# A change to a kernel

A Trainium2 kernel in raw Bass. Each change is traced through the code before it is run; then its result is given, and at the end why.

## The inputs

From the reference program:

~~~python
D_MODEL = 1024
BATCH = 1
SEQ = 256
DEPTH = 2
N_BRANCH = 4
BRANCH_WIDTH = 256
Q_BLOCK = 128
EPS = 1e-6
NEG_BIG = -1e30
DSA_HEADS = 4
DSA_HEAD_DIM = 64
DSA_Q_LATENT = 128
DSA_KV_LATENT = 128
IDX_HEADS = 8
IDX_DIM = 32
TOPK_MAX = 256
RWKV_HEADS = 4
RWKV_HEAD_DIM = 64
RWKV_LORA_W = 64
RWKV_LORA_A = 64
RWKV_LORA_G = 128
RWKV_GN_EPS = 64e-5
MLSTM_HEADS = 4
MLSTM_QK_DIM = 32
MLSTM_V_DIM = 64
MLSTM_CHUNK = 64
CONV_WIDTH = 4
GATE_SOFTCAP = 15.0
FOX_HEADS = 4
FOX_HEAD_DIM = 64
D_FF_DENSE = 2816
N_EXPERTS = 8
TOP_K_EXPERTS = 2
D_FF_EXPERT = 3584
N_DENSE_LAYERS = (DEPTH + 1) // 2
N_MOE_LAYERS = DEPTH // 2
DSA_SPLITS = (DSA_Q_LATENT, DSA_KV_LATENT, IDX_DIM, IDX_HEADS)
RWKV_WIDTH = RWKV_HEADS * RWKV_HEAD_DIM
RWKV_SPLITS = (RWKV_WIDTH, RWKV_WIDTH, RWKV_WIDTH, RWKV_LORA_W, RWKV_LORA_A, RWKV_LORA_G)
FOX_SPLITS = (FOX_HEADS * FOX_HEAD_DIM,) * 3 + (FOX_HEADS,)
GATE_SPLITS = (D_MODEL,) * N_BRANCH
D_IN = sum(GROUP_SPLITS)
~~~

The reference program's inputs, by name, type and shape:

~~~text
x: float32 [1, 256, 1024]
norm_mix_g: float32 [2, 1024]
w_in: float32 [2, 1024, 6964]
dsa_g_cq: float32 [2, 128]
dsa_g_ckv: float32 [2, 128]
dsa_g_kidx: float32 [2, 32]
dsa_w_uq: float32 [2, 128, 4, 128]
dsa_w_qidx: float32 [2, 128, 8, 32]
dsa_w_uv: float32 [2, 4, 128, 64]
rwkv_mu: float32 [2, 1024]
rwkv_w0: float32 [2, 256]
rwkv_w_up: float32 [2, 64, 256]
rwkv_a0: float32 [2, 256]
rwkv_a_up: float32 [2, 64, 256]
rwkv_g_up: float32 [2, 128, 256]
rwkv_k_k: float32 [2, 256]
rwkv_k_a: float32 [2, 256]
rwkv_r_k: float32 [2, 4, 64]
rwkv_ln_g: float32 [2, 256]
rwkv_ln_b: float32 [2, 256]
mlstm_conv_w: float32 [2, 4, 256]
mlstm_conv_b: float32 [2, 256]
mlstm_b_i: float32 [2, 4]
mlstm_b_f: float32 [2, 4]
mlstm_norm_g: float32 [2, 256]
fox_b_f: float32 [2, 4]
w_branch: float32 [2, 4, 256, 1024]
w_out: float32 [2, 1024, 1024]
norm_ffn_g: float32 [2, 1024]
ffn_w1: float32 [1, 1024, 2816]
ffn_w3: float32 [1, 1024, 2816]
ffn_w2: float32 [1, 2816, 1024]
moe_router: float32 [1, 1024, 8]
moe_w1: float32 [1, 8, 1024, 3584]
moe_w3: float32 [1, 8, 1024, 3584]
moe_w2: float32 [1, 8, 3584, 1024]
final_norm_g: float32 [1024]
~~~

## The kernel

This version passes the check below. Parts that the changes do not touch are left out, as marked.

~~~python
import numpy as np
import concourse.bass as bass
import concourse.mybir as mybir
F32 = mybir.dt.float32
F32R = mybir.dt.float32r
ALU = mybir.AluOpType
ACT = mybir.ActivationFunctionType
AX = mybir.AxisListType
P = 128
D = 1024
T = 256
TT = T // P
# ... lines 13 to 34 left out
for _b, _n in enumerate(BRANCH_ORDER):
    for _h in range(2):
        GROUPS[f"gate{_b}{_h}"] = [(Z_GATE + _n * D + _h * 512, 512, 0)]
# ... lines 38 to 46 left out
def _episodes():
    eps, alt = [], 0
    own = {
        "ds_tr": [("dT", 4), ("dTk", 5)],
        "ds_q": [("dQ0", 6), ("dQ1", 7), ("dQi", 4)],
        "ds_dot0": [("dD0_%d" % b, 4 + b) for b in range(4)],
        "ds_dot1": [("dD1_%d" % b, 4 + b) for b in range(4)],
        "ml_D": [("mD0", 4), ("mD1", 5), ("mD2", 6)],
        "ml_qk": [("mQ%d" % h, 4 + h) for h in range(4)],
        "fx_L": [("fL%d" % i, 4 + i) for i in range(4)],
        "fx_T": [("fT%d" % i, 4 + i) for i in range(3)],
        "fx_O": [("fO", 7)],
        "ml_T": [("mT%d" % i, 4 + i) for i in range(3)],
        "ml_N": [("mN", 7)],
        "ml_Y": [("mY", 4)],
        "ds_L": [("dL%d" % i, 4 + i) for i in range(4)],
        "ds_T": [("dP%d" % i, 4 + i) for i in range(3)],
        "ds_O": [("dO0", 7), ("dO1", 4)],
        "ds_Y": [("dY", 5)],
        "rw_lora": [("rKK", 7), ("rW", 4), ("rA", 5), ("rG", 6)],
        "rw_tr": [("rtV", 4), ("rtA", 5), ("rtB", 6), ("rtK", 7), ("rBon", 4)],
        "rw_prod": [("rLT%d" % h, 4 + (1 + h) % 4) for h in range(4)] + [("rKT%d" % h, 4 + (1 + h) % 4) for h in range(4)],
        "rw_x0": [("rX0_0", 4), ("rX0_1", 5)],
        "rw_app": [("rLkV", 4), ("rXA0", 5), ("rXA1", 6)],
        "rw_state": [("rRp", 7), ("rP0", 4), ("rP1", 5), ("rG0", 6), ("rG1", 7), ("rS2", 4), ("rS3", 5)],
        "rw_Y": [("rY", 6)],
        "rw_gn": [("rMean", 7), ("rVar", 4)],
    }
    for j in range(1, 6):
        own["rw_m%d" % j] = [(f"rZ{j}_0", 4), (f"rZ{j}_1", 5), (f"rX{j}_0", 6), (f"rT{j}_0", 7), (f"rX{j}_1", 4), (f"rT{j}_1", 5)]
    own["rw_m5"] = [e for e in own["rw_m5"] if e[0][:2] != "rX"]
    for s in SCHEDULE:
        if s in ("norm_mix", "norm_ffn", "mrg_tr"):
            eps += [(f"{s}{b}", b) for b in range(4)]
        elif s in GROUPS or s.startswith("out"):
            eps += [(s + "a", alt), (s + "b", alt + 1)]
            alt = 2 - alt
        elif s.startswith("br"):
            for h in range(2):
                eps += [(f"{s}{h}a", alt), (f"{s}{h}b", alt + 1)]
                alt = 2 - alt
        else:
            eps += own.get(s, [])
    return eps
EPISODES = _episodes()
EP_BANK = dict(EPISODES)
EP_IN_BANK = [[n for n, b in EPISODES if b == k] for k in range(8)]
EP_NO = {n: EP_IN_BANK[b].index(n) for n, b in EPISODES}
PIECE = 2048
MIX_PIECES = sum(2 if (s in GROUPS or s.startswith("out")) else 1 if s.startswith("br") else 0 for s in SCHEDULE)
DENSE_BLOCKS = FF_DENSE // P
DENSE_GROUPS = -(-DENSE_BLOCKS // 4)
DENSE_PIECES = 4 * DENSE_GROUPS + DENSE_BLOCKS // 2
EXP_GROUPS = FF_EXPERT // 512
EXP_BLOCKS = FF_EXPERT // P
EXP_PIECES = 4 * EXP_GROUPS + EXP_BLOCKS // 2
# ... lines 103 to 112 stand in the diff
THIRDS = HOLD // 32
PLACE_HOLDS = [HOLD if wide else P // 2 for wide in WIDE]
PLACE_MOST = [min(T, 2 * T // max(r, 1)) for r in PLACE_RANK]
OVER_PLACE = list(range(EXPERTS)) + [p for p in range(EXPERTS) if PLACE_MOST[p] > PLACE_HOLDS[p] + HOLD]
OVER_FROM = PLACE_HOLDS + [PLACE_HOLDS[p] + HOLD for p in OVER_PLACE[EXPERTS:]]
# ... lines 118 to 131 stand in the diff
for _l in range(LAYERS):
    for _s in SCHEDULE:
        if _s in SPLIT_GROUPS:
            FIRST_OF[_l, _s] = len(HIGH_SLOT)
            HIGH_SLOT += [0, 1]
        elif _s.startswith("br"):
            FIRST_OF[_l, _s] = len(HIGH_SLOT)
            HIGH_SLOT += [None]
    if _l == 0:
        HIGH_SLOT += [n % HIGH_DENSE for n in range(DENSE_PIECES)]
for _h in HIGH_SLOT:
    SPLIT_NO.append((SPLIT_NO[-1] if SPLIT_NO else 0) + (_h is not None))
SPLIT_LATER = {"gate31": "mrg_tr"}
def next_split(l, s):
    i = SPLIT_GROUPS.index(s) + 1
    if i < len(SPLIT_GROUPS):
        return FIRST_OF[l, SPLIT_GROUPS[i]]
    return FIRST_DENSE if l == 0 else None
def _columns(spec):
    at, out = 0, {}
    for name, n in spec:
        out[name] = (at, n)
        at += n
    return out, at
CONST, N_CONST = _columns([("ident", 128), ("pair_ones", 128), ("pair_mean", 128), ("negtri", 128), ("masks", 256),
                           ("level", 768), ("ident64", 64), ("reset", 256), ("ones", 256), ("before", 128),
                           ("iota", 256), ("pick", 8), ("key", 8), ("place_rank", 8), ("holds", 8), ("over_from", OVERS), ("eps", 1), ("gn_eps", 1), ("one", 1), ("is_f", 1), ("is_i", 1)])
SMALL, N_SMALL = _columns([("w_uq", 512), ("w_qidx", 256), ("w_uv", 256), ("wa_up", 256), ("g_up", 256), ("router", 64),
                           ("g_mix", 8), ("g_ffn", 8), ("mu", 8), ("w0", 2), ("a0", 2), ("k_k", 2), ("k_a", 2), ("r_k", 2),
                           ("ln_g", 2), ("ln_b", 2), ("conv_w", 8), ("conv_b", 2), ("gate_b", 1)])
ROW, N_ROW = _columns([("g_cq", 128), ("g_ckv", 128), ("g_kidx", 32), ("ml_g", 256)])
def constants():
    c = np.zeros((P, N_CONST), np.float32)
    i, j = np.arange(P)[:, None], np.arange(P)[None, :]
    def put(name, value):
        at, n = CONST[name]
        c[:, at:at + n] = value
    put("ident", i == j)
    put("pair_ones", i // 64 == j // 64)
    put("pair_mean", (i // 64 == j // 64) / 64.0)
    put("negtri", np.where(j <= i, 0.0, NEG))
    chunk = i // 64 == j // 64
    put("masks", np.concatenate([(i < j) & chunk, (i <= j) & chunk], 1))
    put("level", np.concatenate([(i < j) & (i // 2 ** (n + 1) == j // 2 ** (n + 1)) & (i // 2 ** n != j // 2 ** n)
                                 for n in range(6)], 1))
    put("ident64", (i % 64) == np.arange(64)[None, :])
    put("reset", (np.arange(256) % 64 != 0)[None, :])
    put("ones", 1.0)
    put("before", i < j)
    put("iota", np.arange(256)[None, :])
    for h in range(4):
        c[[h, 32 + h], CONST["pick"][0] + h] = 1.0
        c[64 + h, CONST["pick"][0] + 4 + h] = 1.0
    put("key", np.where(np.arange(8) == 0, 1e6, -np.arange(8.0))[None, :])
    put("place_rank", np.array(PLACE_RANK, np.float32)[None, :])
    put("holds", np.array(PLACE_HOLDS, np.float32)[None, :])
    put("over_from", np.array(OVER_FROM, np.float32)[None, :])
    put("eps", EPS)
    put("gn_eps", GN_EPS)
    put("one", 1.0)
    put("is_f", i >= 32)
    put("is_i", i < 32)
    return c
def build(nc, x_in, stream, small_in, row_in, const_in, final_in, out):
    sems = {}
    def sem(name):
        if name not in sems:
            sems[name] = nc.alloc_semaphore(name)
        return sems[name]
    def sb(name, shape):
        return nc.alloc_sbuf_tensor(name, shape, F32)
    x = sb("resid", [P, TT, D])
    xn = sb("xn", [P, TT, D])
    small = sb("smalls", [P, N_SMALL])
    row = sb("rows", [P, N_ROW])
    stat = sb("stat", [P, 144])
    over_i = nc.alloc_sbuf_tensor("over_i", [P, 1], mybir.dt.int32)
    place_i = nc.alloc_sbuf_tensor("place_i", [P, EXPERTS + OVERS], mybir.dt.int32)
    slab_at = -(-nc.sbuf_base // 32) * 32
    SLAB = (nc.sbuf_top - slab_at) // 32 * 8
    nc.alloc_sbuf_tensor("slab", [P, SLAB], F32)
    placed = [0]
    def place(name, shape, dtype):
        n = int(np.prod(shape[1:]))
        t = nc.alloc_sbuf_tensor_at(name, shape, dtype, offset=slab_at + 4 * placed[0])
        placed[0] += -(-n // 8) * 8
        assert placed[0] <= SLAB, (name, placed[0], SLAB)
        return t
    def both(name, shape):
        at = placed[0]
        plain = place(name, shape, F32)
# ... lines 223 to 228 stand in the diff
    placed_hT = placed[0]
    hT_h = place("hT_h", [P, KC, T], F32R)
    hT_l = place("hT_l", [P, KC, T], F32R)
    arena_at = placed[0]
    ARENA = SLAB - arena_at
    arena, arena_r = both("arena", [P, ARENA])
    placed[0] = placed_hT
    hT = place("hT", [P, KC, T], F32)
    placed[0] = arena_at
    high_dense = place("high_dense", [P, HIGH_DENSE - HIGH_MIX, PIECE], F32R)
    denseT_h = place("denseT_h", [P, DENSE_BLOCKS, T], F32R)
# ... lines 240 to 265 stand in the diff
        at, n = CONST[name]
        return const_r[:, at:at + n].bitcast(F32) if name in ROUNDED else const[:, at:at + n]
    def exact(name):
        at, n = CONST[name]
        return const_r[:, at:at + n]
    def s_(l, name):
        at, n = SMALL[name]
        return small[:, at:at + n]
    def r_(l, name):
        at, n = ROW[name]
        return row[:, at:at + n]
    top = [0]
    def area(*shape):
        n = int(np.prod(shape))
        a = arena[:, top[0]:top[0] + n]
        top[0] += n
        assert top[0] <= ARENA, top[0]
        if len(shape) == 2:
            a = a.rearrange("p (a b) -> p a b", a=shape[0])
        if len(shape) == 3:
            a = a.rearrange("p (a b c) -> p a b c", a=shape[0], b=shape[1])
        if len(shape) == 4:
            a = a.rearrange("p (a b c d) -> p a b c d", a=shape[0], b=shape[1], c=shape[2])
        return a
    yT = area(4, 2, T)
    gates = area(2, TT, D)
    Zr = area(8, T + 1)
    shared = top[0]
    z_lat = area(TT, 512)
    z_mvo = area(TT, 512)
    z_idx = area(TT, 40)
    conv_in = area(2, T + 3)
    conv = area(2, T)
    conv_s = area(2, T)
    g_pre, g_tmp, g_exp, g_cum, g_pos, g_key = (area(T) for _ in range(6))
    g_pos_h, g_key_h, g_pos_l, g_key_l = (arena_r[:, top[0] - n * T:top[0] - n * T + T] for n in (6, 4, 2, 1))
    foxq, foxk = area(2, T), area(2, T)
    probs = area(TT, 4, T)
    probsT = area(12, P)
    relu = area(8, T)
    mlP = relu.rearrange("p a b -> p (a b)").rearrange("p (a b c) -> p a b c", a=TT, b=4)
    lat_n = area(TT, 2, P)
    lat_sq = area(TT, 2, P)
    ki4 = area(TT, 4, 32)
    ki_sq = area(TT, 32)
    latT = area(2, T)
    kiT = area(T)
    dsq = area(4, T)
    qiT = area(2, T)
    score_r = arena_r[:, top[0]:top[0] + TT * T].rearrange("p (a b) -> p a b", a=TT)
    score = area(TT, T)
    best = area(TT, 8)
    dsO = relu[:, 0:4, :]
    cell = area(TT, 256)
    cell_sq = lat_sq.rearrange("p a b c -> p a (b c)")
    osig = conv_s
# ... lines 322 to 350 left out
    yexp = area(D)
    rank = area(TT, EXPERTS + 1)
    took = area(TT, EXPERTS + 1)
    weight = area(TT, EXPERTS + 1)
    rtmp = area(TT, 64)
    over = area(8)
    of_expert = area(8, EXPERTS)
    of_place = area(8, EXPERTS + OVERS + 1)
    sits = area(EXPERTS, EXPERTS)
    placing = yexp[:, 0:512].rearrange("p (q a e) -> p q a e", q=8, a=EXPERTS)
    outranks = yexp[:, 512:512 + EXPERTS * EXPERTS].rearrange("p (a e) -> p a e", a=EXPERTS)
    key, ranked = over[:, 0:8], rtmp[:, 0, 0:8]
    assert top[0] <= ARENA - D
    final_g = arena[:, ARENA - D:ARENA]
    def bank2(name, n=T):
        return pb[EP_BANK[name]][:, :].rearrange("p (a b) -> p a b", a=512 // n)
    def bank(name):
        return pb[EP_BANK[name]]
    def full(eng, l, name):
        b = EP_BANK[name]
        eng.wait_ge(sem(f"bank{b}_full"), l * len(EP_IN_BANK[b]) + EP_NO[name] + 1)
    def drained(eng, l, name):
        b = EP_BANK[name]
        eng.wait_ge(sem(f"bank{b}_free"), l * len(EP_IN_BANK[b]) + EP_NO[name] + 1)
    def freed(name):
        return sem(f"bank{EP_BANK[name]}_free")
    def begin(eng, l, name):
        b = EP_BANK[name]
        before = l * len(EP_IN_BANK[b]) + EP_NO[name]
        if before:
            eng.wait_ge(sem(f"bank{b}_free"), before)
    def filled(name):
        return sem(f"bank{EP_BANK[name]}_full")
    HEADS = [(h, h // 2, slice(64 * (h % 2), 64 * (h % 2) + 64)) for h in range(4)]
    def tsl(tt):
        return slice(tt * P, tt * P + P)
    ctx_block = nc.Block()
    block = ctx_block.__enter__()
    @block.sync
    def _(sp):
        sp.dma_start(x[:, :, :], x_in.rearrange("b (t p) d -> p (b t) d", p=P)).then_inc(sem("x_in"), 16)
        sp.dma_start(const[:, :], const_in).then_inc(sem("const_in"), 16)
        def load(n, before, i=None, step=0):
            src = stream[n] if i is None else stream[bass.ds(i * step + n, 1)].rearrange("a p n -> (a p) n")
            if before is not None:
                sp.wait_ge(sem("piece_used"), before + 1 if i is None else i * step + (before + 1))
            sp.dma_start(raw(n), src).then_inc(piece_in(n), 16)
        load(0, None)
        sp.dma_start(small[:, :], small_in[0]).then_inc(sem("small0_in"), 16)
        load(1, None)
        sp.dma_start(row[:, :], row_in[0:1, :].broadcast_to([P, N_ROW])).then_inc(sem("row0_in"), 16)
        for n in range(2, RING):
            load(n, None)
        rounds = FIRST_EXPERT // RING - 1
        with sp.Fori(0, rounds) as i:
            for s in range(RING):
# ... lines 407 to 428 stand in the diff
            sp.wait_ge(sem("main_down"), EXPERTS)
# ... lines 430 to 437 stand in the diff
        sp.wait_ge(sem("out_stored"), 16 * TT)
    @block.tensor
    def _(pe):
        mm = nc.tensor.matmul
        pend = [0]
        ident = c_("ident")
        def smm(o, lhsT, rhs, start, stop):
            ins = mm(o, lhsT, rhs, start=start, stop=stop)
            if pend[0]:
                ins.then_inc(sem("piece_used"), pend[0])
                pend[0] = 0
            return ins
        def arrived(n, e=None):
            uses = 16 * RING_USES[n]
            pe.wait_ge(piece_in(n), uses if e is None else e * (16 * EXP_PIECES // RING_OVER) + uses)
        def is_split(n):
            pe.wait_ge(sem("split_lo"), SPLIT_NO[n])
        def parts(o, lhs, rhs, first, last):
            (lh, ll), (rh, rl) = lhs, rhs
            a = smm(o, lh, rh, first, False)
            smm(o, lh, rl, False, False)
            return a, smm(o, ll, rh, False, last)
        def wparts(n, k, width, cols):
            return tuple(w.rearrange("p (k n) -> p k n", n=width)[:, k, cols] for w in (high(n), low(n)))
        def hparts(k, cols=slice(0, T)):
            return hT_h[:, k, cols], hT_l[:, k, cols]
        def fm_part(o, n0, kk, at, width, first=True, last=True):
            is_split(n0 + kk)
            for k in range(4):
                _, ins = parts(o, wparts(n0 + kk, k, 512, slice(at, at + width)), hparts(4 * kk + k),
                               first and kk == 0 and k == 0, last and kk == 1 and k == 3)
            return ins
        def tm_part(o, n0, kk, tt, at=0, width=512, first=True, last=True):
            is_split(n0 + kk)
            for k in range(4):
                _, ins = parts(o, hparts(4 * kk + k, tsl(tt)), wparts(n0 + kk, k, 512, slice(at, at + width)),
                               first and kk == 0 and k == 0, last and kk == 1 and k == 3)
            return ins
        quarters = {}
        def quarter(l, step):
            q = quarters.get((l, step), 0)
            quarters[l, step] = q + 1
            n0 = FIRST_OF[l, step]
            kk, side = divmod(q, 2)
            ep = step + "ab"[side]
            if kk == 0:
                begin(pe, l, ep)
            if step == "z_ml" or step == "out0":
                drained(pe, l, ("norm_mix" if step == "z_ml" else "mrg_tr") + ("3" if kk else "1"))
            if step not in ("z_ml", "z_fox", "z_rw0", "z_rw1"):
                ins = tm_part(bank(ep)[:, :], n0, kk, side)
            elif step == "z_ml" and side:
                fm_part(bank(ep)[0:96, 0:T], n0, kk, 256, 96, last=False)
                for tt in range(TT):
                    ins = tm_part(bank(ep)[:, T + 40 * tt:T + 40 * tt + 40], n0, kk, tt, 352, 40, first=False, last=tt == 1)
            else:
# ... lines 494 to 497 left out
            elif side:
                ins.then_inc(sem("piece_used"), 1)
# ... lines 500 to 514 left out
        def branch_half(l, bi):
# ... lines 516 to 519 left out
            if half == 0:
                arrived(n)
# ... lines 522 to 524 left out
            for tt, ep in ((0, f"br{bi}{half}a"), (1, f"br{bi}{half}b")):
                begin(pe, l, ep)
                for k in range(2):
                    ins = smm(bank(ep)[:, :], yT[:, yi, k, tsl(tt)],
                              raw(n).rearrange("p (k n) -> p k n", k=2)[:, k, half * 512:half * 512 + 512], k == 0, k == 1)
# ... lines 530 to 591 left out
        def probs_transposes(l, eps, src):
            for i, ep in enumerate(eps):
                begin(pe, l, ep)
                for j in range(4):
                    h, tt, sblk = (j, 0, 0) if i == 0 else (2 * (i - 1) + j // 2, 1, j % 2)
                    ins = nc.tensor.transpose(bank(ep)[:, j * P:j * P + P], src[:, tt, h, sblk * P:sblk * P + P], ident)
# ... lines 598 to 702 left out
        def rw_tr(l):
            def turn(ep, src):
                begin(pe, l, ep)
                for tt in range(TT):
                    for blk in range(2):
                        ins = nc.tensor.transpose(bank(ep)[:, tt * 256 + blk * P:tt * 256 + blk * P + P], src(blk, tt), ident)
# ... lines 709 to 720 left out
        def rw_prod(l):
            for pre, src in (("rLT", sa), ("rKT", k2)):
                for h, blk, ps in HEADS:
                    ep = f"{pre}{h}"
                    begin(pe, l, ep)
                    for tt in range(TT):
                        ins = mm(bank2(ep)[:, tt, :].rearrange("p (a b) -> p a b", a=2), src[ps, blk, tsl(tt)],
# ... lines 728 to 907 left out
        def dense():
            drained(pe, 0, "norm_ffn1")
            for g in range(DENSE_GROUPS):
                base = 0 if g % 2 else 4
                blocks = range(4 * g, min(4 * g + 4, DENSE_BLOCKS))
                for w in range(2):
                    n0 = FIRST_DENSE + 4 * g + 2 * w
                    for b in blocks:
                        if w == 0 and b >= 8:
                            pe.wait_ge(sem("dense_mul"), b - 7)
                        for k in range(KC):
# ... lines 919 to 925 left out
                            if b == blocks[-1] and k == 4:
                                first.then_inc(sem("piece_used"), 1)
# ... lines 928 to 945 left out
        pe.wait_ge(sem("const_ready"), 1)
        pe.wait_ge(sem("small0_in"), 16)
        mixer(0)
        dense()
        pe.wait_ge(sem("small1_in"), 16)
        mixer(1)
        def route():
            drained(pe, 1, "norm_ffn1")
            drained(pe, 1, "norm_ffn3")
            for tt in range(TT):
                for k in range(KC):
                    ins = mm(pb[4][:, tt * 8:tt * 8 + 8], hT[:, k, tsl(tt)], s_(1, "router")[:, k * 8:k * 8 + 8], start=k == 0, stop=k == KC - 1)
            ins.then_inc(sem("router_logits"), 1)
            pe.wait_ge(sem("took_done"), 1)
            E1 = EXPERTS + 1
            mm(pb[5][:, 0:E1], c_("before"), took[:, 0, :], start=True, stop=True)
            mm(pb[5][:, E1:2 * E1], c_("ones")[:, 0:P], took[:, 0, :], start=True, stop=False)
            mm(pb[5][:, E1:2 * E1], c_("before"), took[:, 1, :], start=False, stop=True)
            mm(pb[5][:, 2 * E1:3 * E1], c_("ones")[:, 0:P], took[:, 0, :], start=True, stop=False)
            mm(pb[5][:, 2 * E1:3 * E1], c_("ones")[:, 0:P], took[:, 1, :], start=False, stop=True).then_inc(sem("ranks"), 1)
        def gather(tag, wide):
            width = HOLD if wide else P // 2
            for b in range(2):
                for j in range(4):
                    k = 4 * b + j
                    for tt in range(TT):
                        ins = mm(pb[2 + b][:, j * width:j * width + width], xn[:, tt, k * P:k * P + P], pick[:, tt, 0:width],
                                 start=tt == 0, stop=tt == 1)
                ins.then_inc(sem(tag + "gathered"), 1)
            width = HOLD if wide else P
            for tt in range(TT):
                ins = nc.tensor.transpose(pb[7][0:width, tsl(tt)], pickg[:, tt, 0:width], ident)
            ins.then_inc(sem(tag + "gathered"), 1)
        def scatter(tag, s, wide, tt):
            for half in range(2):
                if tt == 1:
                    pe.wait_ge(sem(tag + "added"), s * 4 + (half + 1))
                if wide:
                    ins = mm(pb[4 + half][:, :], pickT[0:HOLD, tsl(tt)], yexp[0:HOLD, half * 512:half * 512 + 512], start=True, stop=True)
                else:
                    hs = slice(64 * half, 64 * half + 64)
                    ins = mm(pb[4 + half][:, :], pickT[hs, tsl(tt)], yexp[hs, 0:512], start=True, stop=True)
                ins.then_inc(sem(tag + "scattered"), 1)
        def side_by_side(bank0, lhsT, rhs, wide, first, last):
            if wide:
                for r in range(THIRDS):
                    for q in range(4):
                        ins = smm(pb[bank0 + r // 2][32 * q:32 * q + 32, 256 * (r % 2):256 * (r % 2) + 256],
                                  lhsT[:, 32 * r:32 * r + 32], rhs[:, 256 * q:256 * q + 256], first and r % 2 == 0, last and r != 0)
            else:
                for half in range(2):
                    ins = smm(pb[bank0][64 * half:64 * half + 64, :], lhsT[:, 0:64], rhs[:, 512 * half:512 * half + 512], first, last)
            return ins
        def up(tag, first, wide, k, g, e):
            if g >= 2:
# ... lines 1001 to 1007 stand in the diff
                if c == KC - 1:
                    ins.then_inc(sem(tag + "up"), 1)
                    pend[0] = 1
                elif c % 2:
                    ins.then_inc(sem("piece_used"), 1)
        def turn(tag, wide, k, g):
            pe.wait_ge(sem(tag + "act"), k * EXP_GROUPS + (g + 1))
            if g >= 1:
                pe.wait_ge(sem(tag + "actT"), k * EXP_GROUPS + g)
            for j in range(THIRDS if wide else 2):
                ins = nc.tensor.transpose(pb[6][:, j * P:j * P + P], act[:, g % 2, j * P:j * P + P], ident)
            ins.then_inc(sem(tag + "turned"), 1)
# ... lines 1020 to 1027 stand in the diff
                    at = b if wide else 4 * (b // 4) + 2 * (b % 2) + b % 4 // 2
                    ins = side_by_side(4, actT[:, at, :], raw(n).rearrange("p (k n) -> p k n", k=2)[:, i, :],
                                       wide, b == 0, b == EXP_BLOCKS - 1)
                if c < EXP_BLOCKS // 2 - 1:
                    ins.then_inc(sem("piece_used"), 1)
            ins.then_inc(sem(tag + "down"), 1)
            pend[0] = 1
        def yexp_ready(tag, s, wide, o):
            pe.wait_ge(sem(tag + "yexp"), s + 1)
            if wide:
                pe.wait_ge(sem(tag + "yexp_more"), o + 1)
        def expert(tag, first, wide, before, after, k, s, o, e=None):
            pe.wait_ge(sem(tag + "hsel"), k + 1)
            up(tag, first, wide, k, 0, e)
            if s is not None:
                yexp_ready(tag, s, before, o)
                scatter(tag, s, before, 0)
            up(tag, first, wide, k, 1, e)
            turn(tag, wide, k, 0)
            if s is not None:
                scatter(tag, s, before, 1)
            for g in range(2, EXP_GROUPS):
                up(tag, first, wide, k, g, e)
                turn(tag, wide, k, g - 1)
            if after is not None:
                pe.wait_ge(sem(tag + "pick"), k + 2)
                pe.wait_ge(sem(tag + "pickT"), k + 1)
                gather(tag, after)
            turn(tag, wide, k, EXP_GROUPS - 1)
            if s is not None:
                pe.wait_ge(sem(tag + "added"), s * 4 + 4)
            down(tag, first, wide, k, e)
        route()
        pe.wait_ge(sem("main_pick"), 1)
        gather("main_", WIDE[0])
        for i in range(EXPERTS):
            expert("main_", FIRST_EXPERT + i * EXP_PIECES, WIDE[i], WIDE[i - 1] if i else None,
                   WIDE[i + 1] if i + 1 < EXPERTS else None, i, i - 1 if i else None, sum(WIDE[:i - 1]) if i else None)
        yexp_ready("main_", EXPERTS - 1, WIDE[-1], sum(WIDE[:-1]))
        for tt in range(TT):
            scatter("main_", EXPERTS - 1, WIDE[-1], tt)
        pe.wait_ge(sem("over_known"), 1)
        more = pe.value_load(over_i[0:1, 0:1], min_val=0, max_val=1)
        with pe.If(more > 0):
            pe.wait_ge(sem("over_ready"), 1)
            pe.wait_ge(sem("over_pick"), 1)
            gather("over_", True)
            for half in range(2):
                ins = mm(pb[4 + half][:, :], yexp[:, 0:P], yexp[:, 0:512], start=True, stop=True)
            ins.then_inc(sem("over_down"), 1)
            pend[0] = 1
            with pe.Fori(0, OVERS) as e:
                expert("over_", PIECES, True, True, True, e, e, e, e)
            pend[0] = 0
            yexp_ready("over_", OVERS, True, OVERS)
            for tt in range(TT):
                scatter("over_", OVERS, True, tt)
    @block.scalar
    def _(act_e):
# ... lines 1087 to 1092 left out
        def split_hi(n, used=None):
            act_e.wait_ge(piece_in(n), 16 * RING_USES[n])
            if used is not None:
                act_e.wait_ge(sem("piece_used"), used + 1)
            a(high(n), raw(n), ACT.Copy).then_inc(sem("split_hi"), 1)
# ... lines 1098 to 1107 left out
        def evac_hT_high(l, step, gains):
            for b in range(4):
                full(act_e, l, f"{step}{b}")
                for kk in range(2):
                    k = 2 * b + kk
                    a(hT_h[:, k, :], pb[b][:, kk * T:kk * T + T], ACT.Copy, scale=gains[:, k:k + 1] if gains is not None else 1.0)\
                        .then_inc(sem("hT_high"), 1)
        def evac_hT(l, step, gains):
            for b in range(2):
                full(act_e, l, f"{step}{b}")
                for kk in range(2):
                    k = 2 * b + kk
                    ins = a(hT[:, k, :], pb[b][:, kk * T:kk * T + T], ACT.Copy, scale=gains[:, k:k + 1] if gains is not None else 1.0)
# ... lines 1121 to 1136 left out
        def step_act(l, s):
            if s == "norm_mix":
                norm_stats(l, 2 * l)
                split_hi(FIRST_OF[l, SPLIT_GROUPS[0]])
                act_e.wait_ge(sem(f"small{l}_in"), 16)
# ... lines 1142 to 1291 left out
        for l in range(LAYERS):
            for s in SCHEDULE:
                following = next_split(l, s) if s in SPLIT_GROUPS else None
                if following is not None:
# ... lines 1296 to 1303 left out
            if l == 0:
# ... lines 1305 to 1314 left out
                for n in range(DENSE_PIECES):
                    if n >= HIGH_MIX:
# ... lines 1317 to 1348 left out
        def expert(tag, wide, before, k, s):
            if before:
                yexp_more(tag, s)
            for g in range(EXP_GROUPS + 1):
# ... lines 1353 to 1356 left out
                if g == 2:
                    if s is not None:
# ... lines 1359 to 1363 left out
        for i in range(EXPERTS):
            expert("main_", WIDE[i], WIDE[i - 1] if i else None, i, i - 1 if i else None)
# ... lines 1366 to 1369 left out
        with act_e.If(more > 0):
            act_e.wait_ge(sem("over_ready"), 1)
            with act_e.Fori(0, OVERS) as e:
                expert("over_", True, True, e, e)
# ... lines 1374 to 1379 left out
    def _(ve):
# ... lines 1381 to 1392 left out
        def split_lo(n):
            ve.wait_ge(sem("split_hi"), SPLIT_NO[n])
            tt_(low(n), raw(n), high(n).bitcast(F32), ALU.subtract).then_inc(sem("split_lo"), 1)
# ... lines 1396 to 1400 left out
        def evac_hT_low(l, step, gains, before):
            for b in range(4):
                for kk in range(2):
                    k = 2 * b + kk
                    if kk == 0:
                        ve.wait_ge(sem("hT_high"), before + k + 2)
                    hi = hT_h[:, k, :].bitcast(F32)
                    if gains is None:
# ... lines 1409 to 1412 left out
        def evac_hT(l, step, gains):
            for b in range(2, 4):
                full(ve, l, f"{step}{b}")
                for kk in range(2):
                    k = 2 * b + kk
                    if gains is None:
# ... lines 1419 to 1439 left out
        def step_vec(l, s):
            if s == "norm_mix":
                norm_rows(2 * l)
                split_lo(FIRST_OF[l, SPLIT_GROUPS[0]])
                ve.wait_ge(sem(f"small{l}_in"), 16)
# ... lines 1445 to 1492 left out
            elif s == "ds_norm":
                drained(ve, l, "z_lata")
                drained(ve, l, "z_latb")
                ve.wait_ge(sem(f"row{l}_in"), 16)
# ... lines 1497 to 1760 left out
        for l in range(LAYERS):
            for s in SCHEDULE:
                following = next_split(l, s) if s in SPLIT_GROUPS else None
                if following is not None:
# ... lines 1765 to 1771 left out
            if l == 0:
# ... lines 1773 to 1781 left out
                for n in range(DENSE_PIECES):
                    if n >= HIGH_MIX:
# ... lines 1784 to 1835 left out
        def places():
# ... lines 1837 to 1842 left out
            link(stt(key, tokens, 8.0, c_("key"), ALU.mult, ALU.add))
            link(tt_(outranks, key.unsqueeze(1).broadcast_to([P, EXPERTS, EXPERTS]),
                     key.unsqueeze(2).broadcast_to([P, EXPERTS, EXPERTS]), ALU.is_gt))
# ... lines 1846 to 1851 left out
            v.tensor_copy(place_i[:, 0:EXPERTS], of_place[:, 6, 0:EXPERTS]).then_inc(sem("placed"), 1)
            link(tt_(key, of_place[:, 7, 0:EXPERTS], c_("holds"), ALU.subtract))
            link(v.tensor_reduce(rtmp[:, 1, 0:1], key, AX.X, ALU.max))
# ... lines 1855 to 1909 left out
        def expert(tag, wide, before, k, s, following):
            hsel_in(tag, wide, k)
            if s is not None:
                yexp_in(tag, s, before)
            for g in range(1, EXP_GROUPS + 1):
                gate_up(tag, wide, k, g - 1)
                if s is not None and g <= TT:
# ... lines 1917 to 1925 left out
        for i in range(EXPERTS):
            expert("main_", WIDE[i], WIDE[i - 1] if i else None, i, i - 1 if i else None, lambda: choose_place(i + 1))
# ... lines 1928 to 1931 left out
        with ve.If(more > 0):
            ve.wait_ge(sem("main_added"), 4 * EXPERTS)
            def choose_over(at):
                choose("over_", True, bass.ds(at, 1))
            v.memset(yexp[:, :], 0.0).then_inc(sem("over_ready"), 1)
            choose_over(EXPERTS)
            with ve.Fori(0, OVERS) as e:
                expert("over_", True, True, e, e, lambda: choose_over(ve.snap(e + (EXPERTS + 1))))
# ... lines 1940 to 1947 left out
            ve.wait_ge(sem("norm_std"), TT * 2 * LAYERS + tt + 1)
            link(v.reciprocal(stat[:, 4 + tt:5 + tt], stat[:, 2 + tt:3 + tt]))
            stt(xn[:, tt, :], x[:, tt, :], stat[:, 4 + tt:5 + tt], final_g, ALU.mult, ALU.mult).then_inc(sem("out_ready"), 1)
    @block.gpsimd
    def _(gp):
        lt = LQ.rearrange("p h t n -> p (h t) n")[:, :, 0:P]
        lvl = c_("level").rearrange("p (a b) -> p a b", a=6)
        for l in range(LAYERS):
            if l == 0:
                gp.wait_ge(sem("const_in"), 16)
            else:
                drained(gp, l - 1, "norm_ffn3")
                gp.dma_start(small[:, :], small_in[l]).then_inc(sem(f"small{l}_in"), 16)
                gp.dma_start(row[:, :], row_in[l:l + 1, :].broadcast_to([P, N_ROW])).then_inc(sem(f"row{l}_in"), 16)
            drained(gp, l, "rLT3")
            for j in range(1, 6):
                if j >= 3:
                    full(gp, l, f"rZ{j - 2}_1")
                nc.gpsimd.tensor_tensor(lev[:, j % 2, :, :], lt, lvl[:, j:j + 1, :].broadcast_to([P, 8, P]), ALU.mult)\
                  .then_inc(sem("rw_level"), 1)
        drained(gp, 1, "out1b")
        gp.dma_start(final_g, final_in.broadcast_to([P, D])).then_inc(sem("final_in"), 16)
    ctx_block.__exit__(None, None, None)
def lay_out(inputs):
    f = {k: np.ascontiguousarray(a) for k, a in inputs.items()}
    pieces = np.zeros((PIECES, P, PIECE), np.float32)
    def columns(n, w):
        v = w.reshape(2, 4, P, w.shape[1]).transpose(0, 2, 1, 3)
        pieces[n:n + 2].reshape(2, P, 4, 512)[:, :, :, :w.shape[1]] = v
        return n + 2
    def rows(n, w):
        m = w.shape[0] // 256
        pieces[n:n + m].reshape(m, P, 2, D)[...] = w.reshape(m, 2, P, D).transpose(0, 2, 1, 3)
        return n + m
    n = 0
    for l in range(LAYERS):
        for s in SCHEDULE:
            if s in GROUPS:
                w = np.zeros((D, 512), np.float32)
                for src, width, dst in GROUPS[s]:
                    w[:, dst:dst + width] = f["w_in"][l][:, src:src + width]
                n = columns(n, w)
            elif s[:2] == "br":
                n = rows(n, f["w_branch"][l, BRANCH_ORDER[int(s[2])]])
            elif s[:3] == "out":
                h = int(s[3])
                n = columns(n, f["w_out"][l][:, 512 * h:512 * h + 512])
        if l == 0:
            for g in range(DENSE_GROUPS):
                for w in (f["ffn_w1"][0], f["ffn_w3"][0]):
                    n = columns(n, w[:, 512 * g:512 * g + 512])
            n = rows(n, f["ffn_w2"][0])
    for e in range(EXPERTS):
        for g in range(EXP_GROUPS):
            for side, w in enumerate((f["moe_w1"][0, e], f["moe_w3"][0, e])):
                v = w[:, 512 * g:512 * g + 512].reshape(4, 2, P, 4, P).transpose(0, 2, 1, 3, 4)
# ... lines 2004 to 2009 stand in the diff
        at, width = SMALL[name]
        small[l, rows_, at:at + width] = value
    for l in range(LAYERS):
        put(l, "w_uq", f["dsa_w_uq"][l].reshape(P, 512))
        put(l, "w_qidx", f["dsa_w_qidx"][l].reshape(P, 256))
        put(l, "w_uv", f["dsa_w_uv"][l].transpose(1, 0, 2).reshape(P, 256))
        put(l, "wa_up", f["rwkv_w_up"][l], slice(0, 64))
        put(l, "wa_up", f["rwkv_a_up"][l], slice(64, 128))
        put(l, "g_up", f["rwkv_g_up"][l])
        put(l, "g_mix", f["norm_mix_g"][l].reshape(KC, P).T)
        put(l, "g_ffn", f["norm_ffn_g"][l].reshape(KC, P).T)
        put(l, "mu", f["rwkv_mu"][l].reshape(8, P).T)
        for name, src in (("w0", "rwkv_w0"), ("a0", "rwkv_a0"), ("k_k", "rwkv_k_k"), ("k_a", "rwkv_k_a"),
                          ("r_k", "rwkv_r_k"), ("ln_g", "rwkv_ln_g"), ("ln_b", "rwkv_ln_b"), ("conv_b", "mlstm_conv_b")):
            put(l, name, f[src][l].reshape(2, P).T)
        put(l, "conv_w", f["mlstm_conv_w"][l].reshape(8, P).T)
        for at, src in ((0, "mlstm_b_i"), (32, "mlstm_b_f"), (64, "fox_b_f")):
            put(l, "gate_b", f[src][l].reshape(4, 1), slice(at, at + 4))
    put(1, "router", f["moe_router"][0].reshape(KC, P, EXPERTS).transpose(1, 0, 2).reshape(P, 64))
    row = np.concatenate([f[k] for k in ("dsa_g_cq", "dsa_g_ckv", "dsa_g_kidx", "mlstm_norm_g")], axis=1)
    return {"x": f["x"], "stream": pieces, "small": small, "row": row, "const": constants(),
            "final_g": f["final_norm_g"].reshape(1, D)}
def kernel(**inputs):
    import concourse.bacc as bacc
    from concourse.bass_utils import run_bass_kernel_spmd
    arrays = lay_out(inputs)
    nc = bacc.Bacc("TRN2", target_bir_lowering=False, num_devices=1)
    args = [nc.dram_tensor(k, a.shape, F32, kind="ExternalInput").ap() for k, a in arrays.items()]
    out = nc.dram_tensor("y", (1, T, D), F32, kind="ExternalOutput").ap()
    build(nc, *args, out)
    r = run_bass_kernel_spmd(nc, [arrays], core_ids=[0])
    return r.results[0]["y"]
~~~

## The check

Each version is built for the chip and then run in the instruction-level simulator with its race detector on. The run must end, and the outputs must be finite and agree with the reference within bounds. A version can fail by a data race, a semaphore race, a deadlock, NaN or inf, wrong values, a read of memory that it has not written, or a refusal by the build. The simulator fills memory that was never written with NaN and refuses most reads of bytes that still belong to an earlier tile.

## Change 1, to the kernel above

~~~diff
--- before.py
+++ after.py
@@ -103,10 +103,13 @@
 FIRST_DENSE = MIX_PIECES
 FIRST_EXPERT = 2 * MIX_PIECES + DENSE_PIECES
 PIECES = FIRST_EXPERT + EXPERTS * EXP_PIECES
-RING, RING_EXPERT, RING_OVER = 5, 17, 14
+RING, RING_EXPERT, RING_OVER = 5, 16, 14
 HIGH_MIX, HIGH_DENSE = 2, 4
 assert EXP_PIECES % RING_OVER == 0
-EXPERT_SLOTS = [(FIRST_EXPERT + i) % RING for i in range(RING)] + list(range(RING, RING_EXPERT))
+PAIRS, PAIRS_OVER, PAIRS_LOW = RING_EXPERT // 2, RING_OVER // 2, 3
+LEFT_AT = [max([0] + [n for n in range(FIRST_EXPERT - RING, FIRST_EXPERT) if n % RING in (2 * i, 2 * i + 1)]) for i in range(PAIRS)]
+PAIR_SLOTS = sorted(range(PAIRS_LOW), key=lambda i: LEFT_AT[i]) + list(range(PAIRS_LOW, PAIRS))
+assert EXP_PIECES % 2 == 0
 PLACE_RANK = [0, 4, 1, 5, 2, 6, 3, 7]
 WIDE = [True, False, True, False, True, False, True, False]
 HOLD = 96
@@ -118,14 +121,18 @@
 assert all(PLACE_MOST[p] <= f + HOLD for p, f in list(zip(OVER_PLACE, OVER_FROM))[EXPERTS:])
 OVERS = len(OVER_PLACE)
 def ring_slot(n):
-    if n < FIRST_EXPERT:
-        return n % RING
+    assert n < FIRST_EXPERT
+    return n % RING
+def pair_slot(n):
     if n < PIECES:
-        return EXPERT_SLOTS[(n - FIRST_EXPERT) % RING_EXPERT]
-    return EXPERT_SLOTS[(n - PIECES) % RING_OVER]
+        return PAIR_SLOTS[(n - FIRST_EXPERT) // 2 % PAIRS]
+    return PAIR_SLOTS[(n - PIECES) // 2 % PAIRS_OVER]
 RING_USES = []
 for _n in range(PIECES + EXP_PIECES):
-    RING_USES.append(1 + sum(ring_slot(_m) == ring_slot(_n) for _m in range(_n)))
+    if _n < FIRST_EXPERT:
+        RING_USES.append(_n // RING + 1)
+    else:
+        RING_USES.append(1 + sum(pair_slot(_m) == pair_slot(_n) for _m in range(FIRST_EXPERT + (_n - FIRST_EXPERT) % 2, _n, 2)))
 SPLIT_GROUPS = [s for s in SCHEDULE if s in GROUPS or s.startswith("out")]
 FIRST_OF = {}
 HIGH_SLOT, SPLIT_NO = [], []
@@ -223,6 +230,7 @@
         placed[0] = at
         return plain, place(name + "_r", shape, F32R)
     const, const_r = both("consts", [P, N_CONST])
+    placed_ring = placed[0]
     ring_a, ring_a_r = both("ring_a", [P, RING, PIECE])
     placed_high = placed[0]
     high_a = place("high_a", [P, HIGH_MIX, PIECE], F32R)
@@ -240,26 +248,32 @@
     denseT_l = place("denseT_l", [P, DENSE_BLOCKS, T], F32R)
     dsil = place("dsil", [P, 4, T], F32)
     placed[0] = placed_high
-    ring_b = place("ring_b", [P, HIGH_MIX, PIECE], F32)
+    placed[0] += HIGH_MIX * PIECE
     hsel = place("hsel", [P, KC, HOLD], F32)
     actT = place("actT", [P, EXP_BLOCKS, HOLD], F32)
     pickT = place("pickT", [P, T], F32)
     assert placed[0] <= arena_at
     placed[0] = arena_at
-    ring_c = place("ring_c", [P, RING_EXPERT - RING - HIGH_MIX, PIECE], F32)
+    pairs_high = place("pairs_high", [P, PAIRS - PAIRS_LOW, 2 * PIECE], F32)
     experts_at = placed[0] - arena_at
+    placed[0] = placed_ring
+    pairs_low = place("pairs_low", [P, PAIRS_LOW, 2 * PIECE], F32)
+    assert placed[0] <= placed_hT
+    def pair(n):
+        i = pair_slot(n)
+        return pairs_low[:, i, :] if i < PAIRS_LOW else pairs_high[:, i - PAIRS_LOW, :]
     def raw(n):
-        i = ring_slot(n)
-        if i < RING:
-            return ring_a[:, i, :]
-        return ring_b[:, i - RING, :] if i < RING + HIGH_MIX else ring_c[:, i - RING - HIGH_MIX, :]
+        if n < FIRST_EXPERT:
+            return ring_a[:, ring_slot(n), :]
+        at = (n - FIRST_EXPERT) % 2 * PIECE
+        return pair(n)[:, at:at + PIECE]
     def low(n):
         return ring_a_r[:, ring_slot(n), :]
     def high(n):
         i = HIGH_SLOT[n]
         return high_a[:, i, :] if i < HIGH_MIX else high_dense[:, i - HIGH_MIX, :]
     def piece_in(n):
-        return sem(f"piece{ring_slot(n)}_in")
+        return sem(f"piece{ring_slot(n)}_in" if n < FIRST_EXPERT else f"pair{pair_slot(n)}_in")
     pb = [nc.alloc_psum_tensor(f"bank{i}", [P, 512], F32) for i in range(8)]
     ROUNDED = ("negtri", "pick", "ident")
     def c_(name):
@@ -407,22 +421,28 @@
                 load(RING + s, s, i, RING)
         for n in range(RING * (rounds + 1), FIRST_EXPERT):
             load(n, n - RING)
-        def load_placed(p, j, n, before, e=None):
+        def load_pair(p, j, n, before, e=None):
             if before is not None:
-                sp.wait_ge(sem("piece_used"), before + 1 if e is None else e * EXP_PIECES + (before + 1))
-            sp.dma_start(raw(n), stream[bass.ds(p * EXP_PIECES + (FIRST_EXPERT + j), 1)].rearrange("a p n -> (a p) n"))\
-              .then_inc(piece_in(n), 16)
-        for n in range(FIRST_EXPERT, FIRST_EXPERT + RING - 1):
-            load(n, n - RING)
-        drained(sp, 1, "out1b")
-        for n in range(FIRST_EXPERT + RING - 1, FIRST_EXPERT + EXP_PIECES):
-            load(n, n - RING_EXPERT if n >= FIRST_EXPERT + RING_EXPERT else None)
+                sp.wait_ge(sem("piece_used"), before + 2 if e is None else e * EXP_PIECES + (before + 2))
+            src = stream[n:n + 2] if p is None else stream[bass.ds(p * EXP_PIECES + (FIRST_EXPERT + j), 2)]
+            sp.dma_start(pair(n), src.rearrange("a p n -> (a p n)").rearrange("(p n) -> p n", p=P)).then_inc(piece_in(n), 16)
+        drained_out = False
+        for j in range(0, EXP_PIECES, 2):
+            n = FIRST_EXPERT + j
+            left = LEFT_AT[pair_slot(n)]
+            if j < RING_EXPERT and j < 2 * PAIRS_LOW - 2 and left < FIRST_EXPERT - 1:
+                load_pair(None, j, n, left - 1)
+            else:
+                if not drained_out:
+                    drained(sp, 1, "out1b")
+                    drained_out = True
+                load_pair(None, j, n, n - RING_EXPERT if j >= RING_EXPERT else None)
         sp.wait_ge(sem("placed"), 1)
         for i in range(1, EXPERTS):
             expert = sp.value_load(place_i[0:1, i:i + 1], min_val=0, max_val=EXPERTS - 1)
-            for j in range(EXP_PIECES):
+            for j in range(0, EXP_PIECES, 2):
                 n = FIRST_EXPERT + i * EXP_PIECES + j
-                load_placed(expert, j, n, n - RING_EXPERT)
+                load_pair(expert, j, n, n - RING_EXPERT)
         sp.wait_ge(sem("over_known"), 1)
         more = sp.value_load(over_i[0:1, 0:1], min_val=0, max_val=1)
         with sp.If(more > 0):
@@ -430,8 +450,8 @@
             sp.wait_ge(sem("over_placed"), 1)
             with sp.Fori(0, OVERS) as e:
                 expert = sp.value_load(place_i[0:1, bass.ds(e + EXPERTS, 1)], min_val=0, max_val=EXPERTS - 1)
-                for j in range(EXP_PIECES):
-                    load_placed(expert, j, PIECES + j, PIECES + j - RING_OVER, e)
+                for j in range(0, EXP_PIECES, 2):
+                    load_pair(expert, j, PIECES + j, PIECES + j - RING_OVER, e)
         for tt in range(TT):
             sp.wait_ge(sem("out_ready"), tt + 1)
             sp.dma_start(out.rearrange("b (t p) d -> p (b t) d", p=P)[:, tt, :], xn[:, tt, :]).then_inc(sem("out_stored"), 16)
@@ -1001,7 +1021,7 @@
                 pe.wait_ge(sem(tag + "act"), k * EXP_GROUPS + (g - 1))
             for c in range(KC):
                 n = first + 4 * g + c // 2
-                if c % 2 == 0:
+                if c % 4 == 0:
                     arrived(n, e)
                 ins = side_by_side(2 * (g % 2), hsel[:, c, :], raw(n).rearrange("p (k n) -> p k n", k=2)[:, c % 2, :],
                                    wide, c == 0, c == KC - 1)
@@ -1020,8 +1040,8 @@
         def down(tag, first, wide, k, e):
             for c in range(EXP_BLOCKS // 2):
                 n = first + 4 * EXP_GROUPS + c
-                arrived(n, e)
                 if c % 2 == 0:
+                    arrived(n, e)
                     pe.wait_ge(sem(tag + "actT"), k * EXP_GROUPS + (c // 2 + 1))
                 for i in range(2):
                     b = 2 * c + i
@@ -2004,6 +2024,8 @@
                 pieces[n:n + 4].reshape(4, P, 2, 4, 2, P)[:, :, :, :, side, :] = v
             n += 4
         n = rows(n, f["moe_w2"][0, e])
+        two = pieces[n - EXP_PIECES:n].reshape(EXP_PIECES // 2, 2, P, PIECE)
+        two.reshape(EXP_PIECES // 2, P, 2, PIECE)[...] = two.transpose(0, 2, 1, 3).copy()
     assert n == PIECES
     small = np.zeros((LAYERS, P, N_SMALL), np.float32)
     def put(l, name, value, rows_=slice(None)):
~~~

### Trace

1. Hunks in order.
- Constants: `RING_EXPERT` goes 17 to 16. `PAIRS`, `PAIRS_OVER`, `PAIRS_LOW = 3`, `LEFT_AT` and `PAIR_SLOTS` replace `EXPERT_SLOTS`.
- `ring_slot` serves mixer and dense pieces only. `pair_slot` serves expert pieces, and `RING_USES` counts per pair.
- Placement: `placed_ring` is saved.
- `ring_b` becomes a skip, `ring_c` becomes `pairs_high`, and `pairs_low` is laid from `placed_ring`. `raw` is rewritten, and `pair` and the `pair{i}_in` semaphores are new.
- SP: `load_pair` moves two pieces per DMA. The lead-in to the first expert and the main and overflow loops are rewritten.
- PE: `arrived` is called once per two pieces in `up` and `down`.
- `lay_out`: each expert's 42 pieces are interleaved in twos.

2. Numbers. `EXP_GROUPS` = 3584/512 = 7, `EXP_BLOCKS` = 28, `EXP_PIECES` = 28 + 14 = 42. `DENSE_BLOCKS` = 22, `DENSE_GROUPS` = 6, `DENSE_PIECES` = 24 + 11 = 35. `PAIRS` = 8, `PAIRS_OVER` = 7. `SCHEDULE` and the z entries of `GROUPS` are left out. The gates give 8 groups, `out0` and `out1` give 2, and there are four `br` steps. With k z-groups, `MIX_PIECES` = 2(10 + k) + 4 = 24 + 2k. The printed names are z_ml, z_fox, z_rw0, z_rw1 and z_lat, and the area `z_mvo` of 512 columns suggests a sixth. So k = 6 gives 36 and `FIRST_EXPERT` = 107, while k = 5 gives 34 and 103. Both are carried below.

3. `lay_out`. `two` is [21, 2, P, 2048]. After the transpose and copy, the memory is read as [21, P, 2, 2048], so partition p of a pair holds piece 0's row and then piece 1's. The `.copy()` avoids an aliasing overwrite. The DMA source flattens two stream pieces and re-splits them as `(p n)` with n = 4096, which matches. `raw(n)` picks `(n - FIRST_EXPERT) % 2 * PIECE`. For overflow, `PIECES - FIRST_EXPERT` = 336 is even, so parity holds.

4. Arrival counts. For n = F (short for `FIRST_EXPERT`), `RING_USES` is 1, so PE waits for 16 on a fresh `pair{i}_in`. For n = F + 16, the same slot appears once before, giving 32. In overflow each pair slot receives 21/7 = 3 loads per expert, and `e * (16 * 42 // 14)` = 48e agrees. In `up`, `c % 4 == 0` hits pieces 4g and 4g+2. In `down`, even c hits 28 + c. All are pair starts, and later matmuls in the pair follow the wait in PE order.

5. Reuse waits in steady state. `load_pair` at j = 16 passes before = F, so it waits for `piece_used` >= F + 2, which means both pieces of the old pair are used. At i = 1, j = 0, n = F + 42 and before = F + 26, in the same slot since 42 - 26 = 16. Could the deferred increment (`pend`) stall this? The last increment of a group rides on the next matmul, whose piece was loaded far ahead in a ring of 16. No cycle appears. In overflow, `e * 42 + before + 2` with before = PIECES + j - 14 is likewise in step.

6. Space. The old `ring_c` held 17 - 5 - 2 = 10 pieces, and `pairs_high` holds 5 × 2 = 10, so `experts_at` is unchanged. `hsel` still begins two pieces past `placed_high`. `pairs_low` is 6 pieces from `placed_ring`, while the ring is 5. Its sixth piece therefore lies exactly on `high_a[:, 0, :]`, short of `hsel`.

7. Who still uses `high_a[0]` when pair 2 (ring slot 4 plus that piece) is loaded? For every split group `HIGH_SLOT += [0, 1]`, so the first piece of `out1` in layer 1 keeps its high half in `high_a[0]`. ACT writes it with `a(high(n), raw(n), ACT.Copy)`, and PE reads it through `wparts`, `high(n)`. The full guard is `drained(sp, 1, "out1b")`, which the old code placed before any load outside the first four.

8. Order of the lead-in for F = 107. The last ring pieces 102..106 sit in slots 2, 3, 4, 0, 1. `LEFT_AT` is [106, 103, 104, 0, ...]. `PAIR_SLOTS` begins [1, 2, 0, 3, ...].
- j = 0: slot 1, left = 103 < 106, early; `load_pair(None, 0, 107, 102)` waits for `piece_used` >= 104. It covers ring slots 2 and 3, and both are done.
- j = 2: slot 2, j < 4, left = 104 < 106, early; it waits for `piece_used` >= 105. Pieces 0..104 are used, so ring slot 4 is free.
- j = 4: slot 0, past the bound, so it waits for `out1b` drained.
The j = 2 load is the one of concern. `LEFT_AT[2]` considers only ring slot 4, because no n satisfies `n % RING` == 5. It never counts the high half.

9. With `out0` and `out1` the closing groups, as the `out1b` guard indicates, pieces 105 and 106 are `out1`'s. Piece 105 has high slot 0. The count of 105 rides on the first matmul of piece 105, before PE's later reads of piece 105 in `tm_part` for sides 0 and 1. ACT's copy into `high(105)` is earlier, since PE waits for the split before that matmul. Nothing makes the DMA wait for these later reads: SP's only conditions are the count of 105 and its own program order. So a 2 MiB DMA writes `high_a[0]` while PE reads it, with no ordering semaphore.

10. Does another group count save it? For F = 103, pieces 98..102 sit in slots 3, 4, 0, 1, 2, giving `LEFT_AT` [101, 102, 99]. Pair 2 then goes first with a wait for 100, while piece 101 still has to use `high_a[0]`. It is safe only if `F % 5 == 0`, when slot 4 belongs to the last piece and pair 2 becomes j = 4, behind the drain. That needs 24 + 2k divisible by 5, so k = 3 or 8. Five printed z names exclude 3. About 2.9k input columns beyond the gates at 512 a group make 8 implausible.

11. Could a DMA's latency hide it? The DMA page of the Trainium skill says the available ordering is a completion semaphore waited on before issue. Latency gives no order, and the race detector works on order. The values could also be damaged, since piece 105's weights would become expert weights, but the unordered access comes first.

12. Remaining places. The early j = 0 pair at F = 107 has both ring slots used, low halves included, since `low(n)` shares the ring slot. `pairs_high` loads all follow `drained(sp, 1, "out1b")`, as the arena loads did before. Pair 0 at j = 4 follows it too.

13. Weighing. Layout, counts, reuse and space hold. The early load of pair 2 overlaps the live high half of `out1`'s first piece under both plausible piece counts. The forecast is a data race between the SP DMA and the PE reads of `high_a[0]`. The residual doubt is the unprinted `SCHEDULE`.

Verdict before the run: it fails with a data race (chance of passing: 8 in 100).

### Result

The version failed with a data race.

~~~text
RaceCondition: Single-core race (core 0)
WRITE(pairs_low_67) without proper synchronization with prior op READ(high_a_53) which is PE instruction #4379, but this WRITE is only synchronized with PE instructions through #4365. The current op is SDMA packets on HWDGE queue of SP (qSPDynamicHW) engines 0,1,2,3,4,5,6,7,8,9,10,11,12,13,14,15 (#112 on engine 0).
Prior Instruction I-6823 :  PE Matmult out=[dt.float32@bank3_set:[[512, 128], [1, 512]]] in=[dt.float32r@high_a_53_set:[[4096, 128], [1, 512]], dt.float32r@hT_l_55_set+128:[[2048, 128], [1, 128]]] start_tensor_calc=False stop_tensor_calc=False tile_size=(128, 128) tile_position=(0, 0) 
Current Instruction I-144 :  SP DMACopy wait:S[piece_used]>=105 out=[dt.float32@pairs_low_67_set+8192:[[12288, 128], [1, 4096]]] in=[dt.float32@stream_set+28573696:[[4096, 128], [1, 4096]]] queue=qSPDynamicHW mode=Copy oob_is_err=True cce_op=AluOpType.bypass single_packet=False ant_dge_precooked=True  update:S[pair2_in]+=16
~~~

## Trying a fix

Steps 6 to 9 already hold the fault. The source offset 28573696 is 109 × 262144, so F = 107 and this is the j = 2 load of `pair2_in`, waiting for 105. The prior op is PE #4379, which reads `high_a_53` with `hT_l_55` into bank3: piece 105, side b. `LEFT_AT[2]` is 104 and must count that piece.

~~~diff
--- before.py
+++ after.py
@@ -108,5 +108,6 @@
 assert EXP_PIECES % RING_OVER == 0
 PAIRS, PAIRS_OVER, PAIRS_LOW = RING_EXPERT // 2, RING_OVER // 2, 3
-LEFT_AT = [max([0] + [n for n in range(FIRST_EXPERT - RING, FIRST_EXPERT) if n % RING in (2 * i, 2 * i + 1)]) for i in range(PAIRS)]
+LEFT_AT = [max([0] + [n for n in range(FIRST_EXPERT - RING, FIRST_EXPERT)
+                      if n % RING in (2 * i, 2 * i + 1) or (2 * i + 1 == RING and n == FIRST_EXPERT - HIGH_MIX)]) for i in range(PAIRS)]
 PAIR_SLOTS = sorted(range(PAIRS_LOW), key=lambda i: LEFT_AT[i]) + list(range(PAIRS_LOW, PAIRS))
 assert EXP_PIECES % 2 == 0
~~~

`LEFT_AT` begins [106, 103, 105], so the order 1, 2, 0 stays and the j = 2 load waits for 106. That count comes from side b's last matmul on piece 105, after PE's wait for the split, so ACT's write and both sides' reads precede the DMA. The increment needs no expert piece, hence no new deadlock. Space and arrival counts are unchanged. The doubt is the left-out lines of `quarter` and a fault hidden later in the expert phase. Chance of passing: 88 in 100.

The patched version passed the check.

The run confirms that the wait for 106 orders the `pair2_in` load after the readers the check follows; no second fault showed, and the patched version was not run on a chip. The patch cures the fault. It keeps the early load and gives up only the overlap of that load with the use of piece 105. That side b's last matmul raises the count rests partly on left-out lines of `quarter`, as the forecast allows. That `FIRST_EXPERT - HIGH_MIX` is the last piece to use `high_a[0]` also rests on `out1` closing the left-out `SCHEDULE`, as the `out1b` guard indicates. No other printed place needs mending.

## Why change 1 failed

The rule comes from the code and the message: a load into reused bytes must be ordered after every earlier read and write of every buffer beneath it. Before the change, early loads went only into ring slots, and `ring_b`, on the high halves, was filled after `drained(sp, 1, "out1b")`. The result on a chip could be wrong. The Trainium skill's architecture page says engines synchronize only through semaphores, so expert weights may replace `out1` weights mid-read.

The trace in hindsight. The forecast was right. Steps 6 to 9 decided it. One clause of step 10 is false: `F % 5 == 0` is not the only safe case. With `F % 5 == 1`, which k = 7 gives (F = 111), slot 4 belongs to piece F - 2, the last user of `high_a[0]`, and the early wait for F - 1 covers it. The forecast does not rest on that clause, since F is 107.

Step 2 inferred the sixth z-group, and steps 9 and 10 rested on the unprinted `SCHEDULE`. The message settles `FIRST_EXPERT` and the use of the high half that matters. The named prior operation is the PE read, not the ACT write. The patched version passed with pair 2 still loaded early, so a later count was enough.

To carry over. When a load is widened so that its destination spans two older buffers, choose its reuse wait so that the load is ordered after the last reads and writes of each buffer under it. Check especially a slot that sticks out past the ring whose residues the formula counts.
